# A change to a kernel

A Trainium2 kernel in raw Bass. Each change is traced through the code before it is run; then its result is given, and at the end why.

## The inputs

From the reference program:

~~~python
D_MODEL = 2048
BATCH = 1
SEQ = 256
DEPTH = 1
CHUNK = 64
N_META = 16
HEAD_DIM = 128
SB_HEADS = 8
FOX_HEADS = 8
SB_WIDTH = SB_HEADS * HEAD_DIM
FOX_WIDTH = FOX_HEADS * HEAD_DIM
MIX_WIDTH = SB_WIDTH + FOX_WIDTH
C_IN = 3 * SB_WIDTH + 4 * FOX_WIDTH + FOX_HEADS
Q_BLOCK = 128
PEER_HEADS = 8
PEER_TOPK = 16
N_KEYS = 128
N_EXPERTS = N_KEYS * N_KEYS
D_KEY = 256
PEER_BLOCK = 128
EPS = 1e-6
N_ATTN_HEADS = 8
ATTN_WIDTH = N_ATTN_HEADS * HEAD_DIM
MOBA_BLOCK = 256
MOBA_TOPK = 3
Q_CHUNK = 32
ROPE_THETA = 10000.0
SSM_WIDTH = D_MODEL // 2
SSM_GROUP = 16
SSM_GROUPS = SSM_WIDTH // SSM_GROUP
SSM_STATE = 64
FFN_HIDDEN = 5632
CONV_WIDTH = 3
N_BRANCHES = 2
N_MOD = 6
IN_WIDTH = 3 * ATTN_WIDTH + SSM_WIDTH + N_BRANCHES * D_MODEL
NEG_INF = -1e30
_drawn_inputs = setup_inputs
def setup_inputs(seed=0):
    out = dict(first_inputs(seed))
    for name, value in second_inputs(seed + 1).items():
        if name != "x":
            out[name + "_2"] = value
    return out
def setup_inputs(seed=0):
    import zlib
    import numpy as np
    out = dict(_drawn_inputs(seed))
    spreads = {}
    factors = {'fox_q_gain': 4.75,
     'fox_k_gain': 5.353,
     'sb_out_gain': 2.991,
     'fox_out_gain': 4.491,
     'norm_ffn': 2.714,
     'b_mod_2': 7.94,
     'norm1_g_2': 8.0,
     'q_norm_g_2': 8.0,
     'k_norm_g_2': 8.0,
     'ssm_lambda_re_2': 64.0,
     'ssm_lambda_im_2': 64.0,
     'ssm_log_dt_2': 64.0,
     'ssm_b_re_2': 64.0,
     'ssm_b_im_2': 64.0,
     'ssm_c_re_2': 64.0,
     'ssm_c_im_2': 64.0,
     'w_glu_2': 3.336,
     'b_glu_2': 196.793,
     'norm2_g_2': 8.0,
     'conv_b_2': 33.473}
    for name, (base, spread) in spreads.items():
        noise = np.random.default_rng([zlib.crc32(name.encode()), seed]).standard_normal(out[name].shape)
        drawn = base * np.exp(spread * noise) if base else spread * noise
        out[name] = __import__('jax').numpy.asarray(drawn.astype(out[name].dtype))
    for name, factor in factors.items():
        out[name] = (out[name] * factor).astype(out[name].dtype)
    return out
~~~

## The kernel

This version passes the check below. Parts that the changes do not touch are left out, as marked.

~~~python
from contextlib import ExitStack, contextmanager
import numpy as np
import concourse.bass as bass
from concourse import mybir
F32 = mybir.dt.float32
F32R = mybir.dt.float32r
BF16 = mybir.dt.bfloat16
I32 = mybir.dt.int32
U32 = mybir.dt.uint32
ALU = mybir.AluOpType
ACT = mybir.ActivationFunctionType
AX = mybir.AxisListType
P = 128
SEQ = 256
META = 16
KEYS = META + SEQ
D = 2048
KC = D // P
HEADS = 8
RING = 4
HALF = 1024
PAIRS = 2
# ... lines 23 to 33 left out
MOD_RING = 4
# ... lines 35 to 46 left out
STREAM = [("w_in", 112), ("w_out", 32), ("w_query", 32), ("peer_u", 256), ("peer_v", 256), ("w_in_2", 128),
          ("w_glu", 8), ("w_attn_br", 16), ("w_ssm_br", 16), ("w_out_2", 32), ("w_up", 176), ("w_down", 88)]
FIRST = {}
_n = 0
for _name, _halves in STREAM:
    FIRST[_name] = _n
# ... lines 53 to 55 left out
class Steps:
# ... lines 57 to 63 left out
    def loop(self, turns, links, first=0):
        with self.eng.Fori(first, turns) as i:
            self.done -= first * links
# ... lines 67 to 71 left out
def quarter(q):
    return slice(q * HALF // 2, (q + 1) * HALF // 2)
def build(nc, d, out):
    ctx = ExitStack()
    with ctx:
        def sb(name, shape, dt=F32):
            return ctx.enter_context(nc.sbuf_tensor(name, shape, dt))
# ... lines 79 to 97 stand in the diff
        up_hi, up_lo = parts("up_parts", KC, 192)
# ... lines 99 to 106 stand in the diff
        ones = sb("ones", [P, P])
        at_scrap = -(-nc.sbuf_base // 32) * 32
        scrap = sb("scrap", [P, SEQ])
        later = scrap[:, 0:P]
        wf = scrap[:, P:].rearrange("p (a b) -> p a b", a=KC)
        mod_rows = scrap[:, P:]
        swap = sb("swap", [P, P])
        ramp = sb("ramp", [P, SEQ])
        onecol = sb("onecol", [P, 63])
        headsel = sb("headsel", [P, HEADS])
        at_causal = -(-nc.sbuf_base // 32) * 32
        causal = sb("causal", [P, 2, KEYS])
        vecs = sb("vecs", [P, 240])
        mod = sb("mod", [P, N_MOD * KC])
        gmod = sb("gmod", [P, KC])
        at_rstd = -(-nc.sbuf_base // 32) * 32
        rstd = sb("rstd", [P, 2, KEYS])
        small = sb("small", [P, 44])
        at_late = -(-nc.sbuf_base // 32) * 32
        late = sb("late", [P, 768])
# ... lines 127 to 131 left out
        small_t = sb("small_t", [P, 10, 16])
        small2 = sb("small2", [P, 2, 32])
        idx = sb("idx", [P, 3, 16], U32)
        PS = ctx.enter_context(nc.psum_tensor("PS", [P, 8, 512], F32))
# ... lines 136 to 170 left out
        ask_hi = split_view("ask_hi", at_big + 4 * 8496, KC, SEQ, SEQ)
        ask_lo = split_view("ask_lo", at_big + 4 * 14640, KC, SEQ, SEQ)
        fox_hi = split_view("fox_hi", at_big + 4 * 24304, 8, SEQ, SEQ)
        fox_lo = split_view("fox_lo", at_big + 4 * 26352, 8, SEQ, SEQ)
# ... lines 175 to 187 left out
        best = region(T0 + 1024 + 768, 16)
        rows_bf = nc.alloc_sbuf_tensor_at("rows_bf", [P, 4, P], BF16, offset=at_rstd)
        rows_one = rows_bf[:, :, :]
        cols_three = [nc.alloc_sbuf_tensor_at(f"cols_three_{t}", [P, 3, P], BF16, offset=offset)
                      for t, offset in enumerate((at_causal, at_causal + 768, at_rstd + 4 * KEYS, at_late + 2048))]
# ... lines 193 to 199 stand in the diff
        lam_sin, lam_sinh = rstd[:, 1, 0:32], rstd[:, 1, 32:64]
        modring_late = region(0, MOD_RING, D)
        modlate = region(32 * SEQ, N_MOD - MOD_FIRST, D)
        cst = region(B2, 2, 32, 32)
        ct = region(B2 + 6144, 2, 32, 32)
# ... lines 205 to 215 left out
        ysh = split_view("ysh", at_big + 4 * (B2 + 6192), 8, SEQ, SEQ)
        ysl = split_view("ysl", at_big + 4 * (B2 + 8240), 8, SEQ, SEQ)
        glug = region(B2, 8, SEQ)
        mhi = split_view("mhi", at_big + 4 * (8 * SEQ - 16), 8, SEQ, SEQ)
        mlo = split_view("mlo", at_big + 4 * (16 * SEQ - 16), 8, SEQ, SEQ)
# ... lines 221 to 225 left out
        early = split_view("early", at_big + 4 * (24 * SEQ + 20), 2 * KC, 320, 320).rearrange("p (h c) w -> p h c w", h=2)
# ... lines 227 to 229 left out
        raw_in = [sem(f"raw_in{s}") for s in range(RING)]
        hi_ready = sem("hi_ready")
        lo_ready = sem("lo_ready")
        quarters_used = sem("quarters_used")
        in_f32, in_hi, in_ready = sem("in_f32"), sem("in_hi"), sem("in_ready")
# ... lines 235 to 245 left out
        squares_mid, squares_pv, squares_end = (sem("squares_" + n) for n in "mid pv end".split())
# ... lines 247 to 254 left out
        mod_rowed, mod_kept, mod_summed = (sem("mod_" + n) for n in "rowed kept summed".split())
# ... lines 256 to 258 left out
        decay_ready, decay_turned, decay_kept = (sem("decay_" + n) for n in "ready turned kept".split())
# ... lines 260 to 264 left out
        sb_z, sb_soft, sb_vt, sb_v, sb_log, sb_after, sb_logw, sb_expw, sb_out, sb_free, sb_squared, sb_added, sb_summed = (
            sem("sb_" + n) for n in "z soft vt v log after logw expw out free squared added summed".split())
        fa_scores, fa_vt, fa_v, fa_max, fa_exp, fa_p, fa_pt, fa_ptc, fa_out, fa_free, fa_squared, fa_added, fa_summed = (
            sem("fa_" + n) for n in "scores vt v max exp p pt ptc out free squared added summed".split())
        ma_free = sem("ma_free")
        ma_staged, ma_scores, ma_v, ma_max, ma_exp, ma_p, ma_pt, ma_ptc, ma_out = (
            sem("ma_" + n) for n in "staged scores v max exp p pt ptc out".split())
# ... lines 272 to 275 left out
        row_ready, best_ready, best_exp, picks_done, picks_turned, picks_ready = (
            sem("pk_" + n) for n in "row best exp done turned ready".split())
        cols_hot, rows_hot, gates_done, gates_used, gelu_used = (
            sem("g_" + n) for n in "cols rows done used gelu".split())
        causal_again = sem("causal_again")
        x2_ready = sem("x2_ready")
        ang_ready, sin_ready, rot_sq, swapped, rot_done = (sem("r_" + n) for n in "ang sin sq swapped done".split())
        lam_in, lam_a, lam_b, lam_c, lam_d = (sem("l_" + n) for n in "in a b c d".split())
        bc_in = [sem(f"s5_bcin{s}") for s in range(2)]
        c_in = sem("s5_cin")
        bc_used, s5_lam, s5_raw, s5_u, s5_bu, s5_angr, s5_sinr, s5_x, s5_y, s5_ys, s5_gel = (
            sem("s5_" + n) for n in "bcused lam raw u bu ang sin x y ys gelu".split())
        up_pre, up_silu, act_ready = (sem("up_" + n) for n in "pre silu ready".split())
        early_hi, early_lo, plain_tile, high_tile, up_scaled = (
            sem(n) for n in "early_hi early_lo plain_tile high_tile up_scaled".split())
# ... lines 291 to 294 left out
        block = ctx.enter_context(nc.Block())
        @block.sync
        def _(sp):
# ... lines 298 to 301 left out
            for name, halves in STREAM:
                with sp.Fori(0, halves // RING) as g:
                    for s in range(RING):
                        sp.wait_ge(lo_ready, g * (2 * RING) + 2 * (FIRST[name] + s + 1))
                        sp.dma_start(raw[:, s, :], d[name][g * RING + s]).then_inc(raw_in[s], 16)
# ... lines 307 to 311 left out
        def _(pool):
# ... lines 313 to 318 left out
            s.link(pool.affine_select(out=ident[:, :], in_=ident[:, :], compare_op=ALU.not_equal, fill=1.0,
                                      base=0, pattern=[[-1, P]], channel_multiplier=1))
            s.link(pool.affine_select(out=later[:, :], in_=later[:, :], compare_op=ALU.is_gt, fill=0.0,
                                      base=0, pattern=[[-1, P]], channel_multiplier=1))
            for shift in (64, -64):
                s.link(pool.affine_select(out=swap[:, :], in_=swap[:, :], compare_op=ALU.not_equal, fill=1.0,
                                          base=shift, pattern=[[-1, P]], channel_multiplier=1))
            s.link(pool.affine_select(out=causal[:, :, :], in_=causal[:, :, :], compare_op=ALU.is_ge, fill=NEG,
                                      base=META, pattern=[[P, 2], [-1, KEYS]], channel_multiplier=1))
            for first, last, base in ((0, 256, META), (256, 400, 0), (400, 416, 0)):
                s.link(pool.affine_select(out=seen[:, first:last], in_=seen[:, first:last], compare_op=ALU.is_gt, fill=0.0,
                                          base=base, pattern=[[1, last - first]], channel_multiplier=-1))
# ... lines 331 to 369 left out
            pool.affine_select(out=causal[:, :, :], in_=causal[:, :, :], compare_op=ALU.is_ge, fill=NEG,
                               base=META, pattern=[[P, 2], [-1, KEYS]], channel_multiplier=1).then_inc(causal_again, 1)
            s.link(pool.memset(swap[:, :], 0.0))
            for shift in (64, -64):
                i = pool.affine_select(out=swap[:, :], in_=swap[:, :], compare_op=ALU.not_equal, fill=1.0,
                                       base=shift, pattern=[[-1, P]], channel_multiplier=1)
# ... lines 376 to 392 left out
        def _(pe):
            def three(out, hi, lo, rhi, rlo, start, stop, **more):
                pe.matmul(out, hi, rhi, start=start, stop=False, **more)
                pe.matmul(out, hi, rlo, start=False, stop=False, **more)
                return pe.matmul(out, lo, rhi, start=False, stop=stop, **more)
            def dense(name, chunk0, width, turns=None, inputs=None):
                first, n = turns or (0, dict(STREAM)[name] // 8)
                if inputs is not None:
                    dense_turn(name, chunk0, width, first, inputs=inputs)
                    first += 1
                with pe.Fori(first, n) as g:
                    dense_turn(name, chunk0, width, g)
# ... lines 405 to 409 left out
            def head_sums(of, width, bank):
                for i in range(4):
                    for q in range(4):
                        o = width - of[4 * i + q].shape[-1]
                        last = pe.matmul(PS[32 * q:32 * q + 32, bank, o:width], onecol[:, 31 - i:63 - i], of[4 * i + q],
                                         start=i == 0, stop=i == 3)
                last.then_inc(head_sum, 1)
            def spread_of(n):
                row = 32 * (n % 4) + n // 4
                return ident[:, row:row + 1].to_broadcast([P, P])
# ... lines 420 to 423 left out
            def dense_turn(name, chunk0, width, g, after=None, inputs=None, halves=None, shift=0, tiles=None):
                h0_ = FIRST[name]
                if True:
                    for c in range(4):
                        pe.wait_ge(banks_free, g * 4 + (chunk0 + c + 1))
                        for half in range(2):
                            for kc in range(8):
                                if kc % 4 == 0:
                                    pe.wait_ge(lo_ready, g * 16 + 2 * (RING + h0_ + 2 * c + half) + kc // 4 + 1)
                                    if inputs is not None and c == 0:
                                        pe.wait_ge(in_ready, inputs + 2 * half + kc // 4 + 1)
                                if tiles is not None and c == 0 and (half + kc == 0 or half * 8 + kc >= 12):
                                    pe.wait_ge(tiles, max(half * 8 + kc + 1, 12))
                                at_ = slice(kc * P, (kc + 1) * P)
                                hi, lo = tuple(t[:, half * 8:, :] for t in ((tok_hi, tok_lo) if name == "peer_u" else (up_hi, up_lo))) if halves is None else halves[half]
                                last = three(PS[:, (c + shift) % 4, 0:width], whi[:, half, at_], wlo[:, half, at_], hi[:, kc, :], lo[:, kc, :],
                                             half == 0 and kc == 0, half == 1 and kc == 7)
                                if kc % 4 == 3:
                                    last.then_inc(quarters_used, 1)
                        if after is not None:
# ... lines 444 to 450 stand in the diff
                        if kc % 4 == 0:
                            pe.wait_ge(lo_ready, 2 * (RING + h0_ + 2 * c + half) + kc // 4 + 1)
# ... lines 453 to 459 stand in the diff
                            last.then_inc(quarters_used, 1)
            def dense_half(name, chunk0, hi, lo):
                h0_ = FIRST[name]
                with pe.Fori(0, dict(STREAM)[name] // 8) as g:
                    for c in range(8):
                        pe.wait_ge(banks_free, g * 8 + (chunk0 + c + 1))
                        for kc in range(8):
                            if kc % 4 == 0:
                                pe.wait_ge(lo_ready, g * 16 + 2 * (RING + h0_ + c) + kc // 4 + 1)
                            at_ = slice(kc * P, (kc + 1) * P)
                            last = three(PS[:, (c + 2) % 4, 0:SEQ], whi[:, c % 2, at_], wlo[:, c % 2, at_],
                                         hi[:, kc, :], lo[:, kc, :], kc == 0, kc == 7)
                            if kc % 4 == 3:
                                last.then_inc(quarters_used, 1)
            def spread(name, turns, first, staged):
                h0_ = FIRST[name]
                def body(g, opening):
                    for b in range(4):
                        pe.wait_ge(stage_lo, g * 4 + (staged + b + 1))
                        for half in range(2):
                            if opening and b == 0 and half == 1:
                                pe.wait_ge(banks_free, 4 + 336 + 2 * FC)
                            for m in range(8):
                                if m % 4 == 0:
                                    pe.wait_ge(lo_ready, g * 16 + 2 * (RING + h0_ + 2 * b + half) + m // 4 + 1)
                                mm = half * 8 + m
                                at_ = slice(m * P, (m + 1) * P)
                                last = three(PS[:, (mm // 2 + 4) % 8, (mm % 2) * SEQ:(mm % 2 + 1) * SEQ], whi[:, half, at_],
                                             wlo[:, half, at_], dn_hi[:, b % 2, :], dn_lo[:, b % 2, :],
                                             opening and b == 0 and mm % 2 == 0, False, skip_group_check=True)
                                if m % 4 == 3:
                                    last.then_inc(quarters_used, 1)
                if first:
                    body(0, True)
                with pe.Fori(1 if first else 0, turns) as g:
                    body(g, False)
            def spread_tokens(name, turns, staged):
                h0_ = FIRST[name]
                def body(g, opening):
                    for b in range(4):
                        opens = opening and b == 0
                        pe.wait_ge(stage_lo, g * 4 + (staged + b + 1))
                        for half in range(2):
                            for q in range(2):
                                pe.wait_ge(lo_ready, g * 16 + 2 * (RING + h0_ + 2 * b + half) + q + 1)
# ... lines 505 to 511 left out
                                last.then_inc(quarters_used, 1)
# ... lines 513 to 652 left out
            for n in range(KC):
                pe.wait_ge(banks_free, 56 + n + 1)
                for half in range(2):
                    hi, lo = (fox_hi, fox_lo) if half == 0 else (sb_hi, sb_lo)
                    for kc in range(8):
                        if kc % 4 == 0:
                            pe.wait_ge(lo_ready, 2 * (RING + FIRST["w_out"] + 2 * n + half) + kc // 4 + 1)
                            if n == 0:
                                pe.wait_ge(in_ready, SPLITS["h"] + 2 * half + kc // 4 + 1)
                        at_ = slice(kc * P, (kc + 1) * P)
                        last = three(PS[:, (n + 2) % 4, 0:SEQ], whi[:, half, at_], wlo[:, half, at_], hi[:, kc, :], lo[:, kc, :],
                                     half == 0 and kc == 0, half == 1 and kc == 7)
                        if kc % 4 == 3:
                            last.then_inc(quarters_used, 1)
# ... lines 667 to 841 left out
            def early_chunk(g, c):
                pe.wait_ge(banks_free, 336 + 4 * g + c + (3 if g == 0 and c < 2 else 1))
                for kc in range(KC):
                    half = kc // 8
                    if kc % 4 == 0:
                        pe.wait_ge(lo_ready, 2 * (RING + FIRST["w_up"] + 8 * g + 2 * c + half) + kc // 4 % 2 + 1)
                    if g == 0 and c == 0 and (kc == 0 or kc >= 12):
                        pe.wait_ge(early_lo, max(kc + 2, 13))
                    at_ = slice(kc % 8 * P, (kc % 8 + 1) * P)
                    last = three(PS[:, c, 0:SEQ + 2], whi[:, half, at_], wlo[:, half, at_], early[:, 0, kc, 0:SEQ + 2],
                                 early[:, 1, kc, 0:SEQ + 2], kc == 0, kc == KC - 1)
                    if kc % 4 == 3:
                        last.then_inc(quarters_used, 1)
# ... lines 855 to 862 left out
        @block.scalar
        def _(sc):
            s = Steps(sc, act_steps)
            f = sc.activation
            def split(g, first, n):
                for k in range(2):
                    m = first + n + k
                    sc.wait_ge(raw_in[m % RING], g * 32 + 16 * (m // RING + 1))
                    for q in range(2):
                        sc.wait_ge(quarters_used, g * 16 + (2 * m + q + 1))
                        f(whi[:, m % PAIRS, quarter(q)], raw[:, m % RING, quarter(q)], ACT.Copy).then_inc(hi_ready, 1)
            def copy_out(name, chunk0, tiles, at, dst, func, width):
                with sc.Fori(0, tiles // 4) as g:
                    for k in range(4):
                        split(g, FIRST[name] + 2 * at, 2 * k + 2)
                        sc.wait_ge(quarters_used, g * 16 + 2 * (PAIRS + FIRST[name] + 2 * (at + k + 1)))
                        f(dst(g * 4 + (at + k)), PS[:, k, 0:width], func).then_inc(banks_free, 1)
            def copy_squares(name, dst, squares_to, width, turns=(0, 4)):
                with sc.Fori(*turns) as g:
                    for k in range(4):
                        split(g, FIRST[name], 2 * k + 2)
                        sc.wait_ge(quarters_used, g * 16 + 2 * (PAIRS + FIRST[name] + 2 * (k + 1)))
                        f(dst(g * 4 + k), PS[:, k, 0:width], ACT.Copy)
                        f(squares_to(g * 4 + k), PS[:, k, 0:width], ACT.Square).then_inc(banks_free, 1)
            def head_root(turn, width):
                sc.wait_ge(head_var, turn + 1)
                f(rstd[:, 0, 0:width], rstd[:, 0, 0:width], ACT.Sqrt).then_inc(head_rstd, 1)
            def split_only(name, tiles):
                with sc.Fori(0, tiles // 4) as g:
                    for k in range(4):
                        split(g, FIRST[name], 2 * k + 2)
            def split_input(n, src, base, group, o, shift=None):
                for k in range(src.shape[1] // group):
                    sc.wait_ge(in_f32, n + k + 1)
                    if shift is not None:
                        for c in range(base + k * group, base + (k + 1) * group):
# ... lines 899 to 905 stand in the diff
                    for k in range(4):
                        if not (end and k == 3):
                            sc.wait_ge(quarters_used, g * 16 + 2 * (PAIRS + FIRST[name] + 2 * k))
                            f((ev_hi if name == "peer_v" else dn_hi)[:, (k + 1) % 2, :], to if to is not None and k == 3 else of(g * 4 + (k + 1)),
                              ACT.Copy).then_inc(stage_hi, 1)
                        if not (end and last and k == 3):
                            split(g, FIRST[name], 2 * k + 2)
# ... lines 913 to 919 left out
                if beside is not None:
# ... lines 921 to 933 left out
            for m in range(2):
                sc.wait_ge(raw_in[m], 16)
                sc.wait_ge(quarters_used, 2 * m + 2)
                f(whi[:, m, :], raw[:, m, :], ACT.Copy).then_inc(hi_ready, 2)
            root(1)
            sc.wait_ge(vecs_in, 32)
            split_input(0, h0, 0, 4, 0)
            f(small[:, 8:24], vecs[:, V_C:V_C + KC], ACT.Silu).then_inc(c_ready, 1)
# ... lines 942 to 949 stand in the diff
            def beside_in(c):
                if c == 6:
                    sc.wait_ge(flog_in, 1)
                    s.link(f(logt, logf, ACT.Abs))
                    s.link(f(logt, logt, ACT.Exp, scale=-1.0))
                    f(logt, logt, ACT.Ln, bias=1.0).then_inc(flog_ln, 1)
# ... lines 956 to 1001 left out
                if c == 53:
                    sc.wait_ge(in_f32, SPLITS["h"] + 1)
                    f(fox_hi[:, 0:4, :], fox_y[:, 0:4, :], ACT.Copy).then_inc(in_hi, 1)
                    sc.wait_ge(mvar, 2)
                    f(rstd[:, 1, 0:SEQ], rstd[:, 1, 0:SEQ], ACT.Sqrt).then_inc(mrstd, 1)
# ... lines 1007 to 1013 stand in the diff
                    f(fox_hi[:, 4:7, :], fox_y[:, 4:7, :], ACT.Copy).then_inc(in_hi, 1)
                    sc.wait_ge(quarters_used, 2 * (PAIRS + 2 * 55 + 1))
                    f(sb_hi, sb_y, ACT.Copy).then_inc(in_hi, 1)
                sc.wait_ge(quarters_used, 2 * (PAIRS + 2 * (c + 1)))
                n, h = c % 8, (c - 24) // 3
# ... lines 1019 to 1036 left out
            split_half(113)
            for c in range(KC):
                split(0, FIRST["w_out"], 2 * c + 2)
# ... lines 1040 to 1046 left out
            for c in range(KC):
                split_half(FIRST["w_query"] + 2 * c + 2)
# ... lines 1049 to 1059 left out
            def gelus(g, start, k):
                split(g, FIRST["peer_u"] + 2 * start, 2 * k + 2)
                sc.wait_ge(quarters_used, g * 16 + 2 * (PAIRS + FIRST["peer_u"] + 2 * (start + k + 1)))
# ... lines 1063 to 1084 left out
            for c in range(GATED, N_SUB):
# ... lines 1086 to 1093 left out
                sc.wait_ge(quarters_used, 2 * (PAIRS + FIRST["peer_u"] + 2 * (c + 1)))
# ... lines 1095 to 1099 left out
            sc.wait_ge(quarters_used, 2 * (PAIRS + FIRST["peer_v"]))
# ... lines 1101 to 1123 left out
            for q in range(4):
                sc.wait_ge(quarters_used, 2 * (PAIRS + FIRST["w_in_2"]) - 3 + q)
# ... lines 1126 to 1187 left out
            for c in range(64):
# ... lines 1189 to 1194 left out
                sc.wait_ge(quarters_used, 2 * (PAIRS + FIRST["w_in_2"] + 2 * (c + 1)))
# ... lines 1196 to 1208 left out
            for k in range(8):
                if k % 2 == 0:
                    split(0, FIRST["w_glu"], k + 2)
                sc.wait_ge(quarters_used, 2 * (PAIRS + FIRST["w_glu"] + k + 1))
# ... lines 1213 to 1274 left out
            sc.wait_ge(quarters_used, 2 * (PAIRS + FIRST["w_up"] + 2 * (EARLY + 4)))
            pre(EARLY + 3)
            silu(EARLY + 3)
            def up_turn(g, end=False):
                for k in range(4):
                    if end and k == 3:
                        sc.wait_ge(quarters_used, 2 * (PAIRS + FIRST["w_down"] - 2) + 1)
                        f(dn_hi[:, 0, :], act[:, 0, :], ACT.Copy).then_inc(stage_hi, 1)
                    split(g, FIRST["w_up"], 2 * k + 2)
                    sc.wait_ge(quarters_used, g * 16 + 2 * (PAIRS + FIRST["w_up"] + 2 * (k + 1)))
# ... lines 1285 to 1296 left out
        def _(dv):
# ... lines 1298 to 1303 left out
            def split(g, first, n):
                for k in range(2):
                    m = first + n + k
                    for q in range(2):
                        dv.wait_ge(hi_ready, g * 16 + (2 * m + q + 1))
                        dv.tensor_tensor(wlo[:, m % PAIRS, quarter(q)], raw[:, m % RING, quarter(q)],
                                         whi[:, m % PAIRS, quarter(q)], ALU.subtract).then_inc(lo_ready, 1)
            def split_only(name, tiles):
                with dv.Fori(0, tiles // 4) as g:
                    for k in range(4):
                        split(g, FIRST[name], 2 * k + 2)
            def split_input(n, src, base, group, o):
                for k in range(src.shape[1] // group):
                    dv.wait_ge(in_hi, n + k + 1)
                    where = slice(base + k * group, base + (k + 1) * group)
                    dv.tensor_tensor(at_lo[:, where, :], src[:, k * group:(k + 1) * group, :], at_hi[:, where, :],
                                     ALU.subtract).then_inc(in_ready, 1)
            def spread_in(name, turns, of, staged, last, lead=0, of_lead=None, beside=None):
                thi, tlo = (ev_hi, ev_lo) if name == "peer_v" else (dn_hi, dn_lo)
                def body(g, end, of, to=None, beside=None):
                    for k in range(4):
                        if not (end and k == 3):
                            dv.wait_ge(stage_hi, g * 4 + (staged + k + 2))
                            dv.tensor_tensor(tlo[:, (k + 1) % 2, :],
                                             to if to is not None and k == 3 else of(g * 4 + (k + 1)), thi[:, (k + 1) % 2, :],
                                             ALU.subtract).then_inc(stage_lo, 1)
                        if not (end and last and k == 3):
                            split(g, FIRST[name], 2 * k + 2)
                        if beside is not None:
                            beside(g, k)
                if lead:
                    dv.wait_ge(stage_hi, staged + 1)
                    dv.tensor_tensor(tlo[:, 0, :], of_lead(0), thi[:, 0, :], ALU.subtract).then_inc(stage_lo, 1)
# ... lines 1337 to 1339 left out
                if beside is not None:
# ... lines 1341 to 1346 left out
            def normalise(turn, width, x, h, group0, gain, shift=None, bank=7):
                o = KEYS - width
                dv.wait_ge(sums, turn)
                link(dv.tensor_scalar(rstd[:, 1, 0:width], PS[:, bank, 0:width], 1.0 / D, EPS, ALU.mult, ALU.add))
                dv.reciprocal(rstd[:, 0, 0:width], rstd[:, 1, 0:width]).then_inc(var_ready, 1)
                def first_split(k):
                    m, q = k // 2, k % 2
                    dv.wait_ge(hi_ready, 2 * m + q + 1)
                    dv.tensor_tensor(wlo[:, m, quarter(q)], raw[:, m, quarter(q)], whi[:, m, quarter(q)],
                                     ALU.subtract).then_inc(lo_ready, 1)
                if turn == 1:
                    first_split(0)
                dv.wait_ge(rstd_ready, turn)
# ... lines 1360 to 1366 stand in the diff
                        i = dv.scalar_tensor_tensor(in_lo_[:, c, :], h[:, c, :], shift(c), in_hi_[:, c, :], ALU.add, ALU.subtract)
                    i.then_inc(in_ready, 1)
                for k in range(4):
                    for c in range(4 * k, 4 * k + 4):
                        i = dv.scalar_tensor_tensor(h[:, c, :], x[:, c, :], gain(c), rstd[:, 0, 0:width], ALU.mult, ALU.mult)
                    i.then_inc(in_f32, 1)
# ... lines 1373 to 1377 left out
            def head_variance(turn, width, bank=4):
                dv.wait_ge(head_sum, turn + 1)
                link(dv.tensor_scalar(rstd[:, 1, 0:width], PS[:, bank, 0:width], 1.0 / P, EPS, ALU.mult, ALU.add))
                dv.reciprocal(rstd[:, 0, 0:width], rstd[:, 1, 0:width]).then_inc(head_var, 1)
# ... lines 1382 to 1393 left out
            dv.memset(small[:, 26:27], 0.0).then_inc(lo_ready, 2 * RING)
            dv.memset(gmod[:, 15:16], 0.0).then_inc(quarters_used, 2 * PAIRS)
            dv.memset(small[:, 27:28], 0.0).then_inc(banks_free, 4)
            dv.memset(small[:, 28:29], 0.0).then_inc(modw_used, MOD_RING)
            for n, one in enumerate((s5_gel, ma_free, ma_free, rot_done, act_ready)):
# ... lines 1399 to 1412 left out
            def add_mod(first, count, bank):
                by_four = lambda v: v.rearrange("p (q r) -> p q r", q=4)
                return dv.tensor_tensor(by_four(mod[:, first:first + count]), by_four(PS[:, bank, P:2 * P])[:, :, 0:count // 4],
                                        by_four(vecs[:, V_BMOD + first:V_BMOD + first + count]), ALU.add)
            dv.wait_ge(c_ready, 1)
            def accumulate(part, kc, acc, row):
                dv.wait_ge(modw_in[kc % MOD_RING], part * (KC // MOD_RING * 16) + (kc // MOD_RING + 1) * 16)
                dv.wait_ge(modw_used, part * KC + (kc + MOD_RING))
                if kc == 0:
                    i = dv.tensor_scalar(acc, row, small[:, 8:9], None, ALU.mult)
                else:
                    i = dv.scalar_tensor_tensor(acc, row, small[:, 8 + kc:9 + kc], acc, ALU.mult, ALU.add)
# ... lines 1425 to 1432 stand in the diff
            def one_variance(part, of):
                link(dv.tensor_scalar(rstd[:, part, 0:SEQ], of, 1.0 / 1024, EPS, ALU.mult, ALU.add))
                dv.reciprocal(rstd[:, part, 0:SEQ], rstd[:, part, 0:SEQ]).then_inc(mvar, 1)
            def fox_mask(h):
                first, second = fox_P[:, 0:META + P], fox_P[:, META + P:]
                dv.wait_ge(fa_scores, h + 1)
                dv.wait_ge(fa_pt, h)
                dv.scalar_tensor_tensor(first, PS[:, 2, 0:META + P], f_tok[:, 0, h:h + 1], causal[:, 0, 0:META + P], ALU.add, ALU.add)
                link(dv.scalar_tensor_tensor(second, PS[:, 2, META + P:416], f_tok[:, 1, h:h + 1], causal[:, 1, :], ALU.add, ALU.add))
                dv.tensor_reduce(small[:, 0:1], first, AX.X, ALU.max)
                link(dv.tensor_reduce(small[:, 1:2], second, AX.X, ALU.max))
                dv.tensor_scalar(small[:, 2:4], small[:, 0:2], -1.0, None, ALU.mult).then_inc(fa_max, 1)
            def fox_weigh(h):
                first, second = fox_P[:, 0:META + P], fox_P[:, META + P:]
                dv.wait_ge(fa_exp, h + 1)
                link(dv.reciprocal(small[:, 6:8], small[:, 4:6]))
                dv.tensor_scalar(first, first, small[:, 6:7], None, ALU.mult)
                dv.tensor_scalar(second, second, small[:, 7:8], None, ALU.mult).then_inc(fa_p, 1)
            def sb_logs(h):
# ... lines 1452 to 1456 left out
                link(dv.tensor_tensor(sb_W, z, sb_L, ALU.subtract))
# ... lines 1458 to 1462 left out
            def beside_in(c):
# ... lines 1464 to 1466 left out
                if c == 3:
                    dv.wait_ge(flog, 1)
                    for q in range(4):
                        rows = slice(32 * q, 32 * q + HEADS)
                        dv.tensor_copy(rstd[rows, 1, 0:KEYS], PS[rows, 5, 0:KEYS]).then_inc(flog_kept, 1)
# ... lines 1472 to 1475 left out
                if c == 7:
                    dv.wait_ge(flog_ln, 1)
                    link(dv.scalar_tensor_tensor(logf, logf, 0.0, logt, ALU.min, ALU.subtract))
# ... lines 1479 to 1524 left out
                if c in (54, 55):
                    if c == 54:
                        dv.wait_ge(in_hi, SPLITS["h"] + 1)
                        dv.tensor_tensor(fox_lo[:, 0:4, :], fox_y[:, 0:4, :], fox_hi[:, 0:4, :], ALU.subtract).then_inc(in_ready, 1)
                    dv.wait_ge(mrstd, 2)
                    for n in range(4 * (c - 54), 4 * (c - 54) + 4):
                        i = dv.scalar_tensor_tensor(sb_y[:, n, :], sb_y[:, n, :], vec(V_SBG + n), rstd[:, 1, 0:SEQ], ALU.mult, ALU.mult)
                    if c == 55:
                        i.then_inc(in_f32, 1)
                        dv.wait_ge(banks_free, 4 + 55)
                        dv.tensor_tensor(fox_y[:, 4:7, :], fox_y[:, 4:7, :], gate1[:, 4:7, META:], ALU.mult).then_inc(in_f32, 1)
# ... lines 1536 to 1542 stand in the diff
            dv.wait_ge(in_hi, SPLITS["h"] + 3)
            dv.tensor_tensor(sb_lo, sb_y, sb_hi, ALU.subtract)
            dv.wait_ge(banks_free, 4 + 56)
            dv.tensor_tensor(fox_y[:, 7, :], fox_y[:, 7, :], gate1[:, 7, META:], ALU.mult).then_inc(in_f32, 1)
            dv.wait_ge(in_hi, SPLITS["h"] + 4)
            dv.tensor_tensor(fox_lo[:, 7, :], fox_y[:, 7, :], fox_hi[:, 7, :], ALU.subtract).then_inc(in_ready, 3)
            split_half(113)
            dv.wait_ge(x0_again, 16)
            def ask_low_tile(c):
                dv.wait_ge(ask_high, c + 1)
                dv.scalar_tensor_tensor(ask_lo[:, c, :], xT[:, c, META:], vec(V_FFN + c), ask_hi[:, c, :],
                                        ALU.mult, ALU.subtract).then_inc(ask_low, 1)
            for c in range(KC):
                if c == 2:
                    keep_mod_rows(1, 6)
                split_half(FIRST["w_out"] + 2 * c + 2)
                if c > 0:
                    ask_low_tile(c - 1)
                split_half(FIRST["w_out"] + 2 * c + 3)
                dv.wait_ge(quarters_used, 2 * (PAIRS + FIRST["w_out"] + 2 * (c + 1)))
# ... lines 1563 to 1568 left out
            def low_tiles(k):
                dv.wait_ge(in_hi, SPLITS["merged"] + k + 1)
                tiles = slice(4 * k, 4 * k + 4)
                dv.tensor_tensor(tok_lo[:, tiles, :], hm[:, tiles, :], tok_hi[:, tiles, :], ALU.subtract).then_inc(in_ready, 1)
# ... lines 1573 to 1576 left out
            for c in range(KC):
                split_half(FIRST["w_query"] + 2 * c + 2)
# ... lines 1579 to 1582 left out
                split_half(FIRST["w_query"] + 2 * c + 3)
# ... lines 1584 to 1594 left out
                for n in (() if c == 0 else (0, 1) if c == 1 else (c,)):
                    dv.wait_ge(quarters_used, 2 * (PAIRS + FIRST["w_query"] + 2 * (n + 1)))
                    dv.tensor_tensor(qx[:, n, :], PS[:, n % 4, 0:SEQ], rstd[:, 0, 0:SEQ], ALU.mult).then_inc(banks_free, 1)
            v1, v2, vb = (small_t[:, k, :] for k in range(3))
            def low(u, n):
                m, q = FIRST["peer_u"] + 2 + n // 2, n % 2
                dv.wait_ge(hi_ready, u * 16 + (2 * m + q + 1))
                dv.tensor_tensor(wlo[:, m % PAIRS, quarter(q)], raw[:, m % RING, quarter(q)],
                                 whi[:, m % PAIRS, quarter(q)], ALU.subtract).then_inc(lo_ready, 1)
# ... lines 1604 to 1712 left out
            dv.wait_ge(quarters_used, 2 * (PAIRS + FIRST["peer_v"]))
# ... lines 1714 to 1732 left out
            def beside_values(g, k):
# ... lines 1734 to 1760 left out
                if 14 <= g < 30 and k < 3:
                    part, kc = divmod(3 * (g - 14) + k, KC)
                    acc, row = modlate[:, part, :], modring_late[:, kc % MOD_RING, :]
# ... lines 1764 to 1772 left out
            for q in range(4):
                dv.wait_ge(quarters_used, 2 * (PAIRS + FIRST["w_in_2"]) - 3 + q)
# ... lines 1775 to 1800 left out
            def turns_left(n):
                sin, cos = s5_sin[n % 2], s5_cos[n % 2]
                dv.wait_ge(s5_raw, n + 1)
                dv.scalar_tensor_tensor(sin, cos, -ROUND, sin, ALU.add, ALU.subtract).then_inc(s5_angr, 1)
# ... lines 1805 to 1886 left out
            def beside_in_2(c):
# ... lines 1888 to 1922 left out
                if c == 59:
                    dv.wait_ge(in_hi, SPLITS["h3"] + 1)
                    dv.tensor_tensor(ysl[:, :, :], p2[:, 24:32, :], ysh[:, :, :], ALU.subtract).then_inc(in_ready, 1)
# ... lines 1926 to 1938 left out
            for k in range(16):
# ... lines 1940 to 1945 left out
                if k in (6, 7):
                    part = slice(4 * (k - 6), 4 * (k - 6) + 4)
                    dv.wait_ge(in_hi, SPLITS["ya"] + k - 5)
                    dv.tensor_tensor(ya_lo[:, part, :], p2[:, 24 + 4 * (k - 6):28 + 4 * (k - 6), :], ya_hi[:, part, :],
                                     ALU.subtract).then_inc(in_ready, 1)
                dv.wait_ge(quarters_used, 2 * (PAIRS + FIRST["w_attn_br"] + k + 1))
# ... lines 1952 to 1954 left out
            def merged_low(q):
                hi, lo = (t[:, 4 * q:4 * q + 4, :] if q < 2 else m[:, 4 * q - 8:4 * q - 4, :]
                          for t, m in ((mg_hi, mhi), (mg_lo, mlo)))
                dv.wait_ge(in_hi, SPLITS["ys"] + q + 1)
                dv.tensor_tensor(lo, h2b[:, 4 * q:4 * q + 4, :], hi, ALU.subtract).then_inc(in_ready, 1)
            for k in range(16):
# ... lines 1961 to 1963 left out
                dv.wait_ge(quarters_used, 2 * (PAIRS + FIRST["w_ssm_br"] + k + 1))
# ... lines 1965 to 1979 left out
            dv.tensor_tensor(early[:, 1, :, SEQ:SEQ + 2], mod[:, 48:64].unsqueeze(2).to_broadcast([P, KC, 2]),
                             early[:, 0, :, SEQ:SEQ + 2], ALU.subtract).then_inc(early_lo, 1)
            def early_low(c):
                dv.wait_ge(early_hi, c + 2)
                dv.scalar_tensor_tensor(early[:, 1, c, 0:SEQ], x2[:, c, :], gmod[:, c:c + 1], early[:, 0, c, 0:SEQ],
                                        ALU.mult, ALU.subtract).then_inc(early_lo, 1)
            for c in range(KC):
# ... lines 1987 to 1990 left out
                dv.wait_ge(quarters_used, 2 * (PAIRS + FIRST["w_out_2"] + 2 * (c + 1)))
# ... lines 1992 to 1995 left out
            def scaled(n):
                dv.wait_ge(quarters_used, 2 * (PAIRS + FIRST["w_up"] + 2 * (n + 1)))
# ... lines 1998 to 2042 left out
            def up_turn(g, end=False):
                for k in range(4):
                    if end and k == 3:
                        dv.wait_ge(stage_hi, N_SUB + 1)
                        dv.tensor_tensor(dn_lo[:, 0, :], act[:, 0, :], dn_hi[:, 0, :], ALU.subtract).then_inc(stage_lo, 1)
# ... lines 2048 to 2062 left out
            for q in range(4):
                dv.wait_ge(quarters_used, 2 * (PAIRS + TOTAL) - 3 + q)
# ... lines 2065 to 2069 left out
def kernel(x, meta_tokens, norm_mix, w_in, b_forget, fox_q_gain, fox_k_gain, sb_out_gain, fox_out_gain, w_out,
# ... lines 2071 to 2078 left out
    def chunks(w):
        w = np.asarray(w).reshape(w.shape[0] // HALF, 8, P, w.shape[-1] // P, P)
        return w.transpose(3, 0, 2, 1, 4).reshape(-1, P, HALF)
    def rows_of(w):
        return w.reshape(-1, P, 2, HALF).transpose(0, 2, 1, 3).reshape(-1, P, HALF)
    a = {}
    rows = np.concatenate([np.asarray(meta_tokens), np.asarray(x)[0]], axis=0)
    a["x"] = rows.reshape(KEYS, KC, P).transpose(2, 1, 0)
    half = P // 2
# ... lines 2088 to 2096 left out
    w_all = np.asarray(w_in)[0]
    order = list(range(24, 48)) + [8 * r + h for h in range(8) for r in range(3)] + list(range(48, 56))
    a["w_in"] = chunks(w_all[:, :56 * P].reshape(D, 56, P)[:, order].reshape(D, 56 * P))
    a["w_f"] = w_all[:, 56 * P:].reshape(KC, P, HEADS).transpose(1, 0, 2)
    a["w_out"] = chunks(np.roll(np.asarray(w_out)[0], HALF, axis=0))
# ... lines 2102 to 2104 left out
    a["peer_u"] = a["peer_u"].reshape(N_SUB, N_SUB, 2, 8, P).transpose(1, 2, 4, 3, 0).reshape(-1, P, HALF)
# ... lines 2106 to 2109 left out
    a["w_in_2"] = chunks(np.asarray(w_in_2)[0].reshape(D, 64, P)[:, order].reshape(D, 64 * P))
# ... lines 2111 to 2114 left out
    up = chunks(np.asarray(w_up_2)[0]).reshape(2, FC, 2, P, HALF)
    a["w_up"] = up.transpose(1, 0, 2, 3, 4).reshape(-1, P, HALF)
# ... lines 2117 to 2123 left out
    for part, (b, c) in enumerate(((ssm_b_re_2, ssm_c_re_2), (ssm_b_im_2, ssm_c_im_2))):
        b = np.asarray(b)[0].reshape(8, 4, 2, half, 16)
        c = np.asarray(c)[0].reshape(8, 4, 2, 16, half)
        for g in range(2):
            s5_b[:, :, g, :, part, g, :] = b[:, :, g].transpose(0, 1, 3, 2)
# ... lines 2129 to 2135 stand in the diff
        drams[name] = nc.dram_tensor(name + "_dram", a[name].shape, mybir.dt.from_np(a[name].dtype),
                                     kind="ExternalInput").ap()
    y = nc.dram_tensor("y_dram", (P, KC, SEQ), F32, kind="ExternalOutput").ap()
    drams["x1"] = nc.dram_tensor("x1_dram", (P, KC, SEQ), F32, kind="Internal").ap()
    build(nc, drams, y)
    r = run_bass_kernel_spmd(nc, [{name + "_dram": a[name] for name in INPUTS}], core_ids=[0])
    return r.results[0]["y_dram"].transpose(2, 1, 0).reshape(1, SEQ, D)
~~~

## The check

Each version is built for the chip and then run in the instruction-level simulator with its race detector on. The run must end, and the outputs must be finite and agree with the reference within bounds. A version can fail by a data race, a semaphore race, a deadlock, NaN or inf, wrong values, a read of memory that it has not written, or a refusal by the build. The simulator fills memory that was never written with NaN and refuses most reads of bytes that still belong to an earlier tile.

## Change 1, to the kernel above

~~~diff
--- before.py
+++ after.py
@@ -79,19 +79,21 @@
         def sem(name):
             return ctx.enter_context(nc.semaphore(name))
         at = -(-nc.sbuf_base // 32) * 32
-        arena = sb("arena", [P, 2 * KC * KEYS])
+        arena = sb("arena", [P, 2 * KC * 320])
         hhi = nc.alloc_sbuf_tensor_at("hhi", [P, KC, KEYS], F32R, offset=at)
-        hlo = nc.alloc_sbuf_tensor_at("hlo", [P, KC, KEYS], F32R, offset=at + KC * KEYS * 4)
+        hlo = nc.alloc_sbuf_tensor_at("hlo", [P, KC, KEYS], F32R, offset=at + KC * 320 * 4)
+        far_hi, far_lo = (nc.alloc_sbuf_tensor_at("far" + part, [P, KC, 320], F32R, offset=at + k * KC * 320 * 4)[:, :, 0:KEYS]
+                          for k, part in enumerate(("_hi", "_lo")))
         def split_view(name, offset, rows, row, wide):
             lead = offset % 32 // 4
             whole = nc.alloc_sbuf_tensor_at(name, [P, lead + rows * row], F32R, offset=offset - 4 * lead)
             return whole[:, lead:lead + rows * row].rearrange("p (a b) -> p a b", a=rows)[:, :, 0:wide]
         def parts(name, rows, beyond, row=SEQ):
-            return [split_view(name + part, at + k * KC * KEYS * 4 + beyond, rows, row, SEQ)
+            return [split_view(name + part, at + k * KC * 320 * 4 + beyond, rows, row, SEQ)
                     for k, part in enumerate(("_hi", "_lo"))]
         sb_hi, sb_lo = parts("sb_parts", 8, 192)
         tok_hi, tok_lo = parts("tok_parts", KC, 192)
-        in_hi_, in_lo_ = parts("in_parts", KC, 192)
+        in_hi_, in_lo_ = parts("in_parts", KC, 320)
         ya_hi, ya_lo = parts("ya_parts", 8, 192)
         at_hi, at_lo = parts("at_parts", 8, 8 * SEQ * 4 + 192)
         mg_hi, mg_lo = parts("mg_parts", 8, 8 * SEQ * 4 + 192)
@@ -99,8 +101,16 @@
         dn_hi, dn_lo = parts("dn_parts", 2, 192)
         ev_hi, ev_lo = hhi[:, 0:2, META:], hlo[:, 0:2, META:]
         raw = sb("raw", [P, RING, HALF])
-        whi = sb("whi", [P, PAIRS, HALF], F32R)
-        wlo = sb("wlo", [P, PAIRS, HALF], F32R)
+        whi_room = sb("whi", [P, PAIRS, HALF + 64], F32R)
+        wlo_room = sb("wlo", [P, PAIRS, HALF + 64], F32R)
+        whi, wlo = whi_room[:, :, 0:HALF], wlo_room[:, :, 0:HALF]
+        def walked(room, m, q=None, block=None):
+            c, c2 = (m - FIRST["w_in"]) // 2, (m - FIRST["w_in_2"]) // 2
+            shift = 63 - c2 if 1 <= c2 < 64 else 4 * (23 - c) if 8 <= c < 24 else 4 * (39 - c) if 24 <= c < 40 else 0
+            first, n = (q * HALF // 2, HALF // 2) if block is None else (block * P, P)
+            return room[:, m % PAIRS, shift + first:shift + first + n]
+        def moves_up(m):
+            return m - FIRST["w_in_2"] in (2, 3) or m - FIRST["w_in"] in (16, 17, 48, 49)
         at_big = -(-nc.sbuf_base // 32) * 32
         big = sb("big", [P, 128 * SEQ])
         ident = sb("ident", [P, P])
@@ -193,7 +203,7 @@
         weight_parts = nc.alloc_sbuf_tensor_at("weight_parts", [P, 3, SEQ], BF16, offset=at_scrap)
         late_gelu = nc.alloc_sbuf_tensor_at("late_gelu", [P, 240], F32, offset=at_small_t)
         rows_end = arena[:, 1088:3136].rearrange("p (b t i) -> p b t i", b=4, t=4)
-        cols_end = arena[:, 5440:7488].rearrange("p (b t i) -> p b t i", b=4, t=4)
+        cols_end = arena[:, 6208:8256].rearrange("p (b t i) -> p b t i", b=4, t=4)
         p2 = region(0, 64, SEQ)
         B2 = 64 * SEQ
         lam_t = [rstd[:, 0, 32 * k:32 * k + 32] for k in range(4)]
@@ -444,7 +454,7 @@
                             after(c)
             def dense_step(name, chunk0, c, inputs=None, width=SEQ):
                 h0_ = FIRST[name]
-                hi, lo = (t[:, :, KEYS - width:] for t in (hhi, hlo)) if name == "w_in" else (in_hi_, in_lo_)
+                hi, lo = (t[:, :, KEYS - width:] for t in (far_hi, far_lo)) if name == "w_in" else (in_hi_, in_lo_)
                 pe.wait_ge(banks_free, 4 + chunk0 + c - 1)
                 for half in range(2):
                     for kc in range(8):
@@ -453,7 +463,8 @@
                             if inputs is not None:
                                 pe.wait_ge(in_ready, inputs + 2 * half + kc // 4 + 1)
                         at_ = slice(kc * P, (kc + 1) * P)
-                        last = three(PS[:, c % 2, 0:width], whi[:, half, at_], wlo[:, half, at_],
+                        m = h0_ + 2 * c + half
+                        last = three(PS[:, c % 2, 0:width], walked(whi_room, m, block=kc), walked(wlo_room, m, block=kc),
                                      hi[:, half * 8 + kc, :], lo[:, half * 8 + kc, :],
                                      half == 0 and kc == 0, half == 1 and kc == 7)
                         if kc % 4 == 3:
@@ -899,7 +910,7 @@
                             i = f(in_hi_[:, c, :], src[:, c - base, :], ACT.Identity, bias=shift(c))
                         i.then_inc(in_hi, 1)
                         continue
-                    f((hhi if o == 0 else at_hi)[:, base + k * group:base + (k + 1) * group, :], src[:, k * group:(k + 1) * group, :],
+                    f((far_hi if o == 0 else at_hi)[:, base + k * group:base + (k + 1) * group, :], src[:, k * group:(k + 1) * group, :],
                       ACT.Copy).then_inc(in_hi, 1)
             def spread_in(name, turns, of, staged, last, lead=0, of_lead=None, beside=None):
                 def body(g, end, of, to=None):
@@ -942,8 +953,8 @@
             def split_quarter(m, q):
                 if q == 0:
                     sc.wait_ge(raw_in[m % RING], 16 * (m // RING + 1))
-                sc.wait_ge(quarters_used, 2 * m + q + 1)
-                f(whi[:, m % PAIRS, quarter(q)], raw[:, m % RING, quarter(q)], ACT.Copy).then_inc(hi_ready, 1)
+                sc.wait_ge(quarters_used, 2 * m + (2 if moves_up(m) else q + 1))
+                f(walked(whi_room, m, q), raw[:, m % RING, quarter(q)], ACT.Copy).then_inc(hi_ready, 1)
             def split_half(m):
                 for q in range(2):
                     split_quarter(m, q)
@@ -1007,7 +1018,8 @@
             for c in range(56):
                 beside_in(c)
                 if c < 55:
-                    split(0, FIRST["w_in"], 2 * c + 2)
+                    split_half(2 * c + 2)
+                    split_half(2 * c + 3)
                 else:
                     split_half(112)
                     sc.wait_ge(in_f32, SPLITS["h"] + 3)
@@ -1360,7 +1372,7 @@
                 def low(k):
                     dv.wait_ge(in_hi, group0 + k + 1)
                     if shift is None:
-                        dv.tensor_tensor(hlo[:, 4 * k:4 * k + 4, o:], h[:, 4 * k:4 * k + 4, :], hhi[:, 4 * k:4 * k + 4, o:],
+                        dv.tensor_tensor(far_lo[:, 4 * k:4 * k + 4, o:], h[:, 4 * k:4 * k + 4, :], far_hi[:, 4 * k:4 * k + 4, o:],
                                          ALU.subtract).then_inc(in_ready, 1)
                         return
                     for c in range(4 * k, 4 * k + 4):
@@ -1425,8 +1437,8 @@
                 i.then_inc(modw_used, 1)
             def split_quarter(m, q):
                 dv.wait_ge(hi_ready, 2 * m + q + 1)
-                dv.tensor_tensor(wlo[:, m % PAIRS, quarter(q)], raw[:, m % RING, quarter(q)],
-                                 whi[:, m % PAIRS, quarter(q)], ALU.subtract).then_inc(lo_ready, 1)
+                dv.tensor_tensor(walked(wlo_room, m, q), raw[:, m % RING, quarter(q)],
+                                 walked(whi_room, m, q), ALU.subtract).then_inc(lo_ready, 1)
             def split_half(m):
                 for q in range(2):
                     split_quarter(m, q)
@@ -1536,7 +1548,8 @@
             for c in range(56):
                 beside_in(c)
                 if c < 55:
-                    split(0, FIRST["w_in"], 2 * c + 2)
+                    split_half(2 * c + 2)
+                    split_half(2 * c + 3)
             split_half(112)
             dv.wait_ge(in_hi, SPLITS["h"] + 2)
             dv.tensor_tensor(fox_lo[:, 4:7, :], fox_y[:, 4:7, :], fox_hi[:, 4:7, :], ALU.subtract)
@@ -2129,7 +2142,7 @@
             s5_c[:, g, :, part, :, g, :] = c[:, :, g].transpose(0, 3, 1, 2)
     a["s5_b"] = s5_b.reshape(8, P, 2, P)
     a["s5_c"] = s5_c.reshape(8, P, 2, 4, 32).transpose(1, 2, 0, 3, 4).reshape(P, 2, 32, 32)
-    nc = bacc.Bacc("TRN2", target_bir_lowering=False, num_devices=1)
+    nc = bacc.Bacc("TRN2", target_bir_lowering=False, num_devices=1, dynamic_dma_scratch_size=8192)
     drams = {}
     for name in INPUTS:
         a[name] = np.ascontiguousarray(a[name])
~~~

### Trace

1. The hunks, in order.
- Setup: `arena` grows from 2·16·272 to 2·16·320 floats. `hlo` and every `parts` low base move from 17408 to 20480 bytes. `far_hi`/`far_lo` are new, with row stride 320. `in_parts` starts 320 bytes in rather than 192.
- Rooms: `whi`/`wlo` become slices of [P, 2, 1088]. `walked` and `moves_up` are new.
- `cols_end` moves from 5440 to 6208.
- `dense_step` reads `far_*` and `walked(...)`.
- ScalarE: `split_input` writes `far_hi`, `split_quarter` writes `walked`, and the w_in loop calls `split_half` twice.
- VectorE: `low` writes `far_lo`, `split_quarter` uses `walked`, and its w_in loop changes likewise.
- `dynamic_dma_scratch_size=8192` is added.

2. Space. `arena` grows by 1536 floats, or 6144 bytes. Each room grows by 2·64·4 = 512 bytes. Together that is 7168 bytes. The Trainium skill's SBUF page gives a 16 KiB descriptor reserve on this chip. Reducing that to 8192 returns 8192 bytes, if the reserve was at that value before. Growth is below the return. Whether Pool DMAs need more than 8 KiB of ring depends on omitted lines.

3. Arena bounds. The low base is float 5120. `far_hi` covers 0..5120 and `far_lo` 5120..10240, the exact arena size. `hlo` ends at 5120+4352 = 9472. `tok_lo` covers 5168..9264. `in_lo_` covers 5200..9296. `at_parts` starts at 8384 bytes, float 2096, and ends at 4144. Offsets 192, 320 and 20480 are multiples of 32, so `lead` follows only from `at`, which is rounded. Every view is inside the tensor.

4. Does `cols_end` keep its place relative to the low views? Before, 5440−4352 = 1088. Now 6208−5120 = 1088, equal to the start of `rows_end`. Its end, 8256, is 3136 into the half, as before. It keeps its relation to `tok_lo`.

5. The w_in input. ScalarE writes `far_hi[:, 0:4, :]` and so on, then `in_hi`. VectorE `low(k)` waits `in_hi >= group0 + k + 1`, then writes `far_lo[:, 4k:4k+4, o:]` from `h - far_hi` and increments `in_ready`. With width 272, o is 0. PE reads `t[:, :, KEYS - width:]` of the same two names after `in_ready`. For width 256 it starts at column 16 of the 320-wide row, the same META skip. Writer and reader agree. Other readers of `hhi` for w_in would be in omitted PE lines; none is printed.

6. The shift table.
- w_in: c 0..7 gives 0. c=8 gives 60, c=9 gives 56, c=23 gives 0. c=24 gives 60, c=39 gives 0. c 40..55 gives 0, and m=112 is c=56, shift 0.
- w_in_2: c2=0 gives 0, c2=1 gives 62, c2=2 gives 61, c2=63 gives 0. For c2=64, `w_glu`, it is 0 again.
- During w_in, c2 is negative; during w_in_2, c is far above 40. The branches cannot cross.
- The largest extent is 62+1024 = 1086, below 1088, so slot 0 does not enter slot 1.

7. Falling shifts. Does a new quarter land on columns PE still needs? Take m=18 (c=9) over m=16 (c=8). The old chunk has q0 at [60, 572) and q1 at [572, 1084). New q0 is [56, 568), inside old q0 plus free columns. ScalarE waits `2*18+0+1 = 37`. The initial 4 plus 33 quarters covers chunks 0..15 and q0 of chunk 16. New q1 is [568, 1080), touching the tail of old q0 and old q1. Its wait of 38 covers both. New q0 ends at 568 where new q1 begins. For w_in_2 the step is 1 and the argument is identical. PE blocks `block*P` for kc 0..3 end exactly at shift+512, so the quarter boundary agrees.

8. Rising shifts. They occur at c=8 (0 to 60), c=24 (0 to 60) and c2=1 (0 to 62). These are m offsets 16, 17, then 48, 49, then 2, 3. `moves_up` lists precisely these. For m=16, new q0 [60, 572) touches old q1 [512, 1024). The wait is now 2·16+2 = 34, which covers q1 of chunk 14. At c=40 the previous shift is 0, so nothing rises. This hazard closes on the `2 if moves_up(m)` arm.

9. VectorE has no quarters_used wait in `split_quarter`. It waits `hi_ready >= 2m+q+1`, which ScalarE raises only after its own wait. The low write therefore inherits the PE completion. Its read of old `whi` is finished before `lo_ready`, before PE's use, before ScalarE's rewrite. PE increments sit on the last matmul of the quarter, and the TensorE page states that matmuls complete in program order.

10. Can the stronger wait hang? At turn c=7 ScalarE asks for m=16 with both quarters of chunk 14 used. PE's output 7 needs `banks_free >= 4+chunk0+7-1`, which outputs up to 5 supply, and ScalarE's turns before 7 have ended. The q1 wait was 34 in any case, directly afterwards. `split` and two `split_half` calls give the same m order and the same increments. For w_in_2, offsets 2 and 3 need PE to have used chunk 0; the surrounding lines are omitted, but within `split_half` the next wait is equal.

11. Plain `whi` writers. The first two chunks, `first_split(0)`, and the peer_v split of w_in_2 chunk 0 write shift 0, and `walked` reads shift 0 there. Does the w_in_2 loop split through `split_half`? Its lines are omitted; a plain `split` there would disagree with PE. Nothing printed shows one.

12. `in_parts` moved by 32 floats: kc 0..7 is 80..2128 and kc 8..15 is 2128..4176. `ya_hi` (48..2096) touches only kc 0..7. `at_hi` (2096..4144) now also touches the tail of kc 7, which PE uses earlier than kc 8. A guard sized for kc 8 onward covers kc 7. A group of four `at_hi` rows, 3120..4144, touches kc 11..15, with kc 11 again in the earlier quarter.

13. The handover at c=55: `sb_hi` at 48..2096 is written after `quarters_used >= 2*(PAIRS + 2*55 + 1)`, so half 0 of output 55 is done. `far_hi` rows 0..7 now reach 2560, and row 8 starts beyond 2096. `sb_lo` at 5168..7216 sits the same way against `far_lo` row 8 at 7680, and it waits for `in_hi` after that. The overwrite stays in consumed rows.

14. Operands: F32R stationary slices at 4-byte multiples are element aligned, as the SBUF page asks, odd shifts included. Partitions stay on dim 0.

15. Weighing. The riskiest new access is the rising q0 write at c=8, 24 and c2=1, closed by `moves_up`. The remaining doubt is in omitted lines: other users of `hhi`, the arena or `split`, and the smaller scratch. The printed lines forecast a pass.

Verdict before the run: it passes the check (chance of passing: 80 in 100).

### Result

The version passed the check. It also gave the right result on a Trainium2 chip.

## Why change 1 passed

A near version failed with a data race:

~~~text
RaceCondition: Single-core race (core 0)
WRITE(sb_parts_lo_54) without proper synchronization with prior op READ(far_hi_51) which is PE instruction #2994, but this WRITE is only synchronized with PE instructions through #2976.
Prior Instruction I-4626 :  PE Matmult out=[dt.float32@PS_set+512:[[4096, 128], [1, 256]]] in=[dt.float32r@far_hi_51_set+4176:[[5120, 128], [1, 256]], dt.float32r@wlo_set+1728:[[2176, 128], [1, 128]]] start_tensor_calc=False stop_tensor_calc=False tile_size=(128, 128) tile_position=(0, 0) 
[cut]
~~~

From that version to this one:

~~~diff
--- before.py
+++ after.py
@@ -82,5 +82,5 @@
         arena = sb("arena", [P, 2 * KC * 320])
         hhi = nc.alloc_sbuf_tensor_at("hhi", [P, KC, KEYS], F32R, offset=at)
-        hlo = nc.alloc_sbuf_tensor_at("hlo", [P, KC, KEYS], F32R, offset=at + KC * KEYS * 4)
+        hlo = nc.alloc_sbuf_tensor_at("hlo", [P, KC, KEYS], F32R, offset=at + KC * 320 * 4)
         far_hi, far_lo = (nc.alloc_sbuf_tensor_at("far" + part, [P, KC, 320], F32R, offset=at + k * KC * 320 * 4)[:, :, 0:KEYS]
                           for k, part in enumerate(("_hi", "_lo")))
@@ -90,5 +90,5 @@
             return whole[:, lead:lead + rows * row].rearrange("p (a b) -> p a b", a=rows)[:, :, 0:wide]
         def parts(name, rows, beyond, row=SEQ):
-            return [split_view(name + part, at + k * KC * KEYS * 4 + beyond, rows, row, SEQ)
+            return [split_view(name + part, at + k * KC * 320 * 4 + beyond, rows, row, SEQ)
                     for k, part in enumerate(("_hi", "_lo"))]
         sb_hi, sb_lo = parts("sb_parts", 8, 192)
@@ -204,5 +204,5 @@
         late_gelu = nc.alloc_sbuf_tensor_at("late_gelu", [P, 240], F32, offset=at_small_t)
         rows_end = arena[:, 1088:3136].rearrange("p (b t i) -> p b t i", b=4, t=4)
-        cols_end = arena[:, 5440:7488].rearrange("p (b t i) -> p b t i", b=4, t=4)
+        cols_end = arena[:, 6208:8256].rearrange("p (b t i) -> p b t i", b=4, t=4)
         p2 = region(0, 64, SEQ)
         B2 = 64 * SEQ
~~~

The rule comes from the code and the message: a write into arena bytes must be ordered after the last matmul that reads them, under any name.

The easiest break is the handover in output 55. Before writing `sb_hi`, ScalarE waits `quarters_used` at 2*(PAIRS + 2*55 + 1) = 226. That is the initial 4, 220 for outputs 0 to 54, and 2 for half 0 of output 55. VectorE then writes `sb_lo` after `in_hi`, so rows 8 to 15 may still be in use.

The near version widened `far_hi` to floats 0 to 5120 but kept `k * KC * KEYS * 4` in `parts`, so `sb_lo` began at 4352 + 48 = 4400. The message's read at `far_hi_51_set+4176` is row 13 (13*320 + 16), columns 4176 to 4432. It overlaps `sb_lo` by 32 floats. Its `wlo_set+1728` is 1088 + 5*128, half 1, kc 5, and `PS_set+512` is bank 1, which agrees with output 55. The write was ordered only through #2976; the read is #2994.

With `k * KC * 320 * 4`, `sb_lo` is 5168 to 7216. It touches only `far_lo` rows 0 to 6, all consumed in half 0. `sb_hi`, 48 to 2096, touches only `far_hi` rows 0 to 6.

The trace in hindsight. The forecast was right. Step 13 decided it: it took the wait at output 55, the `sb_lo` range 5168 to 7216 and the start of `far_lo` row 8 at 7680, and this is the place where the near version raced. Step 3 supplied the bases.



Step 2 left the smaller scratch open, step 11 the splits of w_in_2 in omitted lines, and step 12 leaned on guards that are not printed. The pass settles these for the simulator, and the correct chip result shows no harm in that run.

To carry over. When rows in a shared buffer are widened, recompute the base of every alias of its second half, and compare each alias's range with the rows that the existing wait has already released.
